# A change to a kernel

A Trainium2 kernel in raw Bass. Each change is traced through the code before it is run; then its result is given, and at the end why.

## The inputs

From the reference program:

~~~python
D_MODEL = 1024
BATCH = 1
SEQ = 256
DEPTH = 1
NORM_EPS = 1e-6
GDN_HEADS = 4
GDN_HEAD_DIM = 128
GDN_WIDTH = GDN_HEADS * GDN_HEAD_DIM
GDN_CONV = 4
GDN_CHUNK = 64
NSA_HEADS = 8
NSA_KV_GROUPS = 2
NSA_GROUP_HEADS = NSA_HEADS // NSA_KV_GROUPS
NSA_HEAD_DIM = 64
NSA_WIDTH = NSA_HEADS * NSA_HEAD_DIM
NSA_KV_WIDTH = NSA_KV_GROUPS * NSA_HEAD_DIM
CMP_BLOCK = 32
CMP_STRIDE = 16
CMP_HIDDEN = 128
SEL_BLOCK = 64
SEL_COUNT = 16
WINDOW = 512
Q_BLOCK = 128
ROPE_THETA = 500000.0
ROPE_DIM = NSA_HEAD_DIM // 4
FORCED_SCORE = 1000.0
NEG_INF = -1e30
FFN_HIDDEN = -(-8 * D_MODEL // (3 * 256)) * 256
IN_SIZES = (3 * GDN_WIDTH, GDN_WIDTH, GDN_HEADS, GDN_HEADS,
            NSA_WIDTH, NSA_KV_WIDTH, NSA_KV_WIDTH, NSA_KV_WIDTH, NSA_KV_WIDTH, NSA_KV_WIDTH, NSA_KV_WIDTH,
            3 * NSA_HEADS, D_MODEL, D_MODEL)
IN_WIDTH = 4 * GDN_WIDTH + 2 * GDN_HEADS + NSA_WIDTH + 6 * NSA_KV_WIDTH + 3 * NSA_HEADS + 2 * D_MODEL
D_MIX = D_MODEL
HEAD_DIM = 64
TOP_K = 2
def setup_inputs(seed=0):
    out = dict(first_inputs(seed))
    for name, value in second_inputs(seed + 1).items():
        if name != "x":
            out[name + "_2"] = value
    return out
def setup_inputs(seed=0):
    import zlib
    import numpy as np
    out = dict(_drawn_inputs(seed))
    spreads = {}
    factors = {'cmp_pos_k': 8.0,
     'cmp_pos_v': 5.399,
     'f_b_in_2': 2.828,
     'f_freq_2': 3.152,
     'norm2_g_2': 3.166,
     'b_group_2': 5.32,
     'b_router_2': 6.145,
     'final_g_2': 2.954}
    for name, (base, spread) in spreads.items():
        noise = np.random.default_rng([zlib.crc32(name.encode()), seed]).standard_normal(out[name].shape)
        drawn = base * np.exp(spread * noise) if base else spread * noise
        out[name] = jnp.asarray(drawn.astype(out[name].dtype))
    for name, factor in factors.items():
        out[name] = (out[name] * factor).astype(out[name].dtype)
    return out
~~~

## The kernel

This version passes the check below. Parts that the changes do not touch are left out, as marked.

~~~python
from contextlib import ExitStack
import concourse.bass as bass
from concourse import mybir
F32 = mybir.dt.float32
I32 = mybir.dt.int32
ALU = mybir.AluOpType
ACT = mybir.ActivationFunctionType
AX_X = mybir.AxisListType.X
P = 128
T = 256
NB = T // P
D = 1024
KT = D // P
H_GDN, DH_GDN = 4, 128
CHUNK = 64
# ... lines 16 to 19 left out
NSA_H, NSA_G, NSA_D = 8, 2, 64
NSA_R = NSA_H // NSA_G
ROPE_HALF = NSA_D // 8
N_HEADS64 = NSA_H + 6 * NSA_G
CMP_BLOCK, CMP_STRIDE = 32, 16
# ... lines 25 to 31 left out
N_EXP, N_GRP, EPG = 32, 4, 8
DE = 512
# ... lines 34 to 37 left out
SLOTS = 6
Q_COLS = D // 4
BANK = 512
# ... lines 41 to 61 left out
N_COLS = C_FIN + KT
R_ALOG, R_DT, R_ONORM = 0, 4, 8
R_FIN1 = R_ONORM + DH_GDN
R_FIN2 = R_FIN1 + D
R_BIAS = R_FIN2 + D
R_IOTA = R_BIAS + N_GRP + N_EXP
R_BIG = R_IOTA + 64
N_ROWS = R_BIG + N_EXP
SHARED = {
# ... lines 71 to 87 left out
    "filter_scalar": [("filt_sin", 3), ("kern_abs_ready", 1), ("kern_odd_ready", 1)],
    "filter_vector": [("arg_ready", 3), ("kern_ready", 1), ("kern_abs_summed", 1), ("kern_split", 1), ("kernF_ready", 1)],
    "mix_tensor": [("four_projected", 2), ("scale_wide", 1), ("four1_made", 4), ("four2_made", 1), ("fo_summed", 1), ("z_turned", 2),
        ("zF_made", 4), ("conv_made", 1), ("hy_summed", 1), ("out2_made", 2)],
    "mix_scalar": [("four_ready", 2), ("scale_ready", 1), ("four1_ready", 4), ("y_fo_ready", 1), ("fo_squared", 1), ("fo_root", 1),
# ... lines 93 to 99 stand in the diff
def since(stage, n):
    return PLACE.get(stage, (stage, 0))[1] + n
class Signals:
    def __init__(self, nc, ctx):
        self.nc, self.ctx, self.known = nc, ctx, {}
# ... lines 105 to 109 left out
def spread(ap, axis, n):
    ap = ap.unsqueeze(axis)
    shape = list(ap.shape)
    shape[axis] = n
    return ap.broadcast_to(shape)
def two_layer_program(nc, dram, dump=None):
    with ExitStack() as ctx:
        sig = Signals(nc, ctx)
        def sb(name, *shape, dt=F32):
            return ctx.enter_context(nc.sbuf_tensor("sb_" + name, [P, *shape], dt))[:]
        ps = ctx.enter_context(nc.psum_tensor("ps", [P, 8, BANK], F32))[:]
        ring = sb("ring", SLOTS, 4096)
        squares = sb("squares", N_SQ, P)
        cols = sb("cols", N_COLS)
        rows = sb("rows", N_ROWS)
        x = sb("x", NB, D)
        hT = sb("hT", KT, T)
# ... lines 127 to 135 left out
        ring_units = ring[:, 4:6, :].rearrange("p s (u n) -> p (s u) n", n=1024)
# ... lines 137 to 164 left out
        ident = sq(IDENT)
# ... lines 166 to 292 left out
        down_part = own[:, 2, 0:Q_COLS]
        acc = ps[:, 4:8, :].rearrange("p q (b n) -> p q b n", b=NB)
        by_quarter = lambda t: t.rearrange("p b (q n) -> p q b n", q=4)
# ... lines 296 to 298 left out
        side_sums = stat[:, 4:8].rearrange("p (b i) -> p b i", b=NB)
        junk = merge[:, :, 1, :]
        pick4 = [own[:, 4, 256 * n:256 * (n + 1)].rearrange("p (b j c) -> p b j c", b=NB, j=4) for n in range(2)]
        pickT = [own[:, 5, 256 * n:256 * (n + 1)].rearrange("p (b t) -> p b t", b=NB) for n in range(2)]
# ... lines 303 to 305 left out
        ITEM_SLOTS = ((4, 5, 3), (1, 0, 2))
        FIRST_SLOTS = (3, 4, 5)
        SPARE_ITEM = 2
        SPARE = ([nsa_flat[:, k * DE:(k + 1) * DE] for k in range(5)] + [raw_flat[:, 1556 + k * DE:1556 + (k + 1) * DE] for k in range(3)],
                 [m_unit[1][:, 0:DE], m_unit[1][:, DE:], m_unit[3][:, 0:DE], m_unit[3][:, DE:], gatedT_flat[:, 0:DE], gatedT_flat[:, DE:],
                  silu_z[:, 0, :], silu_z[:, 1, :]])
        squares_flat = squares.rearrange("p n t -> p (n t)")
# ... lines 313 to 318 stand in the diff
        def item_steps(pe):
            def group(j):
                return slice(CAP * j, CAP * (j + 1))
            def gather(par):
                for b in range(NB):
# ... lines 324 to 327 left out
            def turn(bank, part):
                for c in range(2):
                    m = pe.transpose(ps[:, bank, c * P:(c + 1) * P], part[:, c * P:(c + 1) * P], ident)
# ... lines 331 to 333 left out
            def gate_up(w, tiles=range(KT)):
                for k in tiles:
                    for j in range(4):
                        m = pe.matmul(ps[group(j), 2, 0:256], hgT[:, k, :], w[j // 2][k][:, (j % 2) * 256:(j % 2 + 1) * 256],
                                      start=(k == 0), stop=(k == KT - 1))
                return m
            def turn_products():
                return turn(3, gu_part)
            def turn_picks(par, bank=3, at=256):
                for b in range(NB):
                    m = pe.transpose(ps[:, bank, at + b * P:at + (b + 1) * P], pick4[par][:, b].rearrange("p j c -> p (j c)"), ident)
                return m
            def down(slot, bank=1, pieces=slice(0, 2)):
                w = ring[:, slot, :].rearrange("p (s f q n) -> p s f q n", s=2, f=4, q=4)
                out = ps[:, bank, Q_COLS:2 * Q_COLS].rearrange("p (s n) -> p s n", s=2)
# ... lines 349 to 352 left out
            def down_spare():
                for s in range(2):
                    for f in range(4):
                        for q in range(4):
                            m = pe.matmul(ps[group(q), 1, Q_COLS + s * P:Q_COLS + (s + 1) * P], actT[:, f, :],
                                          SPARE_DOWN[4 * s + f][:, q * P:(q + 1) * P], start=(f == 0), stop=(f == 3))
                return m
            def scatter(par, b, at=slice(0, Q_COLS), stop=False):
                for q in range(4):
                    m = pe.matmul(acc[:, q, b, at], pickT[par][group(q), b, :], down_part[group(q), at],
                                  start=False, stop=stop, skip_group_check=True)
                return m
            return gather, turn_rows, gate_up, turn_products, turn_picks, down, down_spare, scatter
        def item_picks(dve, link, par):
# ... lines 367 to 374 left out
            for b in range(NB):
                at = NB + b
# ... lines 377 to 397 left out
        def arrived(eng, what):
            slot, use = where[what]
            eng.wait_ge(sig(f"slot{slot}_loaded"), 16 * use)
# ... lines 401 to 407 left out
        def _(sp):
            sp.dma_start(x[:, 0, :], dram["x"][:, 0, :]).then_inc(sig("x0_loaded"), 16)
            sp.dma_start(squares[:, IDENT, :], dram["squares"][:, IDENT, :]).then_inc(sig("ident_loaded"), 16)
            sp.dma_start(x[:, 1, :], dram["x"][:, 1, :]).then_inc(sig("x1_loaded"), 16)
            sp.dma_start(cols, dram["cols"]).then_inc(sig("cols_loaded"), 16)
            for n, what in enumerate(stream):
# ... lines 414 to 421 left out
                elif n == 0:
                    sp.dma_start(dst[:, 0:2048], dram["w_in"][0][:, K_LO].rearrange("p k n -> p (k n)")).then_inc(sig("w_in0_loaded"), 16)
# ... lines 424 to 432 left out
                sp.dma_start(dst, src).then_inc(sig(f"slot{slot}_loaded"), 16)
                if n == 2:
                    sp.dma_start(squares[:, 1:, :], dram["squares"][:, 1:, :]).then_inc(sig("squares_loaded"), 16)
                if n == 1:
                    sp.dma_start(rows, dram["rows"]).then_inc(sig("rows_loaded"), 16)
                    sp.dma_start(rope, dram["rope"]).then_inc(sig("nsa_const_loaded"), 16)
                    sp.dma_start(vis, dram["vis"]).then_inc(sig("nsa_const_loaded"), 16)
                    sp.dma_start(cmp_w2, dram["cmp_w2"]).then_inc(sig("nsa_const_loaded"), 16)
                    sp.dma_start(emb, dram["emb"]).then_inc(sig("filter_small_loaded"), 16)
                    sp.dma_start(filt_in, dram["filt_in"]).then_inc(sig("filter_small_loaded"), 16)
                    sp.dma_start(filt_mid, dram["filt_mid"].rearrange("p a n -> p (a n)")).then_inc(sig("filter_small_loaded"), 16)
                    sp.dma_start(w_route, dram["w_route"]).then_inc(sig("mix_const_loaded"), 16)
            sp.wait_ge(sig("o_made"), N_CHUNK)
            for name, dst in (("dft_fwd", own[:, 0, :]), ("dft_par", own[:, 1, 0:2 * T]), ("decay", own[:, 4, :])):
                sp.dma_start(dst, dram[name].rearrange("p a n -> p (a n)")).then_inc(sig("filter_loaded"), 16)
            sp.dma_start(filt_out, dram["filt_out"]).then_inc(sig("filter_loaded"), 16)
            wait_used(sp, ("branch", 0))
            def load_gate_up(n):
                sp.dma_start(ring[:, n % 3, :], dram["w_gu"][n].rearrange("p k h n -> p (k h n)")).then_inc(sig(f"gu{n % 3}_loaded"), 16)
            def load_down(n):
                sp.dma_start(dn_home[n], dram["w_dn"][n].rearrange("p f n -> p (f n)")).then_inc(sig(f"dn{n // 2}_loaded"), 16)
            def load_in2(c):
                slot = IN2_SLOTS[c]
                sp.dma_start(ring[:, slot, :], dram["w_in2"][c].rearrange("p k n -> p (k n)")).then_inc(sig(f"slot{slot}_loaded"), 16)
            load_gate_up(0)
            wait_used(sp, ("branch", 1))
            for name, dst in (("dft_inv", own[:, 2, :]), ("dft_time", own[:, 3, :])):
                sp.dma_start(dst, dram[name].rearrange("p a n -> p (a n)")).then_inc(sig("mix_const_loaded"), 16)
# ... lines 461 to 491 left out
            for half, slot in enumerate(OUT2_SLOTS):
                sp.wait_ge(sig("last_product"), since("last_product", 7))
                sp.dma_start(ring[:, slot, :], dram["w_out2"][half].rearrange("p k n -> p (k n)")).then_inc(sig(f"slot{slot}_loaded"), 16)
            def load_part(par, expert, n, slot, signal=None):
                src = dram["w_exp"][expert].rearrange("p i n -> p (i n)")[:, n * 4096:(n + 1) * 4096] if isinstance(expert, int) \
                    else dram["w_exp"][bass.ds(expert, 1)].rearrange("e p i n -> p (e i n)")[:, n * 4096:(n + 1) * 4096]
                sp.dma_start(ring[:, slot, :], src).then_inc(sig(signal or f"item{par}_{n}_loaded"), 16)
            def load_item(par, expert, parts=range(3)):
                for n in parts:
                    if n == 0:
                        sp.wait_ge(sig("item_gu_made"), expert - 1)
                    if n == 2:
                        sp.wait_ge(sig("item_down_made"), expert - 1)
                    load_part(par, expert, n, ITEM_SLOTS[par][n])
            def load_spare(n, first, end, to):
                src = dram["w_exp"][SPARE_ITEM].rearrange("p i n -> p (i n)")[:, n * 4096 + first * DE:n * 4096 + end * DE]
                sp.dma_start(to, src).then_inc(sig("spare_loaded"), 16)
            sp.wait_ge(sig("u2_projected"), 6)
            for n, slot in enumerate(FIRST_SLOTS):
                load_part(0, 0, n, slot, "first_down_loaded" if n == 2 else None)
            load_part(1, 1, 0, ITEM_SLOTS[1][0])
            sp.wait_ge(sig("prod_ready"), since("prod_ready", 1))
            load_spare(0, 0, 5, nsa_flat[:, 0:5 * DE])
            load_spare(0, 5, 8, raw_flat[:, 1556:1556 + 3 * DE])
            load_spare(1, 4, 6, gatedT_flat)
            gate = dram["w_exp"][EXTRA_ITEM].rearrange("p i n -> p (i n)")
# ... lines 518 to 520 left out
            for n in range(3):
                sp.dma_start(GATE_HOMES[n], gate[:, 2 * n * DE:2 * (n + 1) * DE]).then_inc(sig("extra_loaded"), 16)
# ... lines 523 to 525 left out
            for n in range(3, 5):
                sp.dma_start(GATE_HOMES[n], gate[:, (n + 3) * DE:(n + 4) * DE]).then_inc(sig("extra_loaded"), 16)
            sp.wait_ge(sig("out2_made"), since("out2_made", 2))
            load_part(1, 1, 1, ITEM_SLOTS[1][1])
            load_part(1, 1, 2, ITEM_SLOTS[1][2])
            load_spare(1, 6, 8, silu_z.rearrange("p b n -> p (b n)"))
            down = dram["w_exp"][SPARE_ITEM].rearrange("p i n -> p (i n)")[:, 8192:12288]
            for n, to in enumerate(SPARE_DOWN[4:], 4):
# ... lines 534 to 539 stand in the diff
            sp.wait_ge(sig("item_gu_made"), 2)
            load_item(1, EXTRA_ITEM, (1,))
            load_part(1, EXTRA_ITEM + 2, 0, ITEM_SLOTS[1][0])
            load_item(1, EXTRA_ITEM, (2,))
            load_item(0, 4, (1,))
            sp.wait_ge(sig("item_gu_made"), 4)
            load_item(1, EXTRA_ITEM + 2, (1, 2))
            load_item(0, 6)
# ... lines 548 to 558 stand in the diff
                  .then_inc(sig(f"last_down{i}_loaded"), 16)
            sp.wait_ge(sig("table_ready"), since("table_ready", 1))
            sp.wait_ge(sig("last_down_made"), 2)
            n_over = sp.value_load(table_i[0:1, 16:17], min_val=0, max_val=16)
            with sp.If(n_over > 0):
                with sp.Fori(0, n_over) as i:
                    sp.wait_ge(sig("over_next"), i + 1)
                    expert = sp.value_load(table_i[0:1, bass.ds(i, 1)], min_val=0, max_val=N_EXP - 1)
                    for n, slot in enumerate(ITEM_SLOTS[0]):
                        sp.dma_start(ring[:, slot, :], dram["w_exp"][bass.ds(expert, 1)].rearrange("e p i n -> p (e i n)")[:, n * 4096:(n + 1) * 4096])\
                          .then_inc(sig("over_loaded"), 16)
            for half in range(2):
                for b, signal in ((1, "out_vector"), (0, "out_scalar")):
                    at = slice(half * BANK, (half + 1) * BANK)
                    sp.wait_ge(sig(signal), half + 1)
                    sp.dma_start(dram["out"][:, b, at], x[:, b, at]).then_inc(sig("out_stored"), 16)
            sp.wait_ge(sig("out_stored"), 16 * 2 * NB)
        @block.gpsimd
        def _(pool):
# ... lines 578 to 580 left out
            for t in (inv, invT):
                for r in DIAGONAL:
                    pool.tensor_copy(t[r].rearrange("p b h n -> p (b h) n"), spread(ident[r, r], 1, NB * H_GDN)).then_inc(sig("inverse_started"), 1)
# ... lines 584 to 587 left out
        def _(pe):
            def transposes(bank, sources, signal):
                for n, s in enumerate(sources):
                    m = pe.transpose(ps[:, bank, n * P:(n + 1) * P], s, ident)
# ... lines 592 to 597 left out
            def project_block(c, b):
                w = arrived(pe, ("w_in", c)).rearrange("p (k n) -> p k n", n=BANK)
                width = 288 if c == 6 else BANK
# ... lines 601 to 603 left out
                for k in range(KT):
# ... lines 605 to 611 left out
            for b in range(NB):
                pe.wait_ge(sig(f"x{b}_loaded"), 16)
# ... lines 614 to 712 left out
            def attention_step(t):
                if t == 0:
                    pe.wait_ge(sig("roped"), since("roped", 1))
                    for s in range(2):
                        for g in range(NSA_G):
                            for b in range(NB):
                                for l2 in range(2):
                                    at = (2 * s + g) * P + b * CHUNK
# ... lines 721 to 748 left out
                elif t == 4:
                    pe.wait_ge(sig("kv_cmp_ready"), since("kv_cmp_ready", 1))
                    for b in range(NB):
                        for r in range(NSA_R):
                            at = (b * NSA_R + r) * NSA_G * CMP_STRIDE
# ... lines 754 to 957 left out
            def gate_up(n):
                w, s, done = gu_weights(n), gu_sums(n), 3 * (n - 1)
                main, p2, p5, p3 = (made_half(n, j) for j in range(4))
                pe.wait_ge(sig(f"gu{n % 3}_loaded"), 16 * (n // 3 + 1))
# ... lines 962 to 979 left out
            def down(n, order):
# ... lines 981 to 983 left out
                pe.wait_ge(sig(f"dn{n // 2}_loaded"), 32 if n < N_FC - 1 else 16)
# ... lines 985 to 999 left out
            def mix_weights(slot):
                pe.wait_ge(sig(f"slot{slot}_loaded"), 16 * (len(stream) // 4 + 1 if slot < 4 else 1))
# ... lines 1002 to 1061 left out
            for ct in range(NHT):
                at = ps[:, ct // 2, (ct % 2) * T:(ct % 2 + 1) * T]
# ... lines 1064 to 1084 left out
            project_mixed([(0, 0), (0, 1)], range(NHT, KT), y_fo, True, False)
# ... lines 1086 to 1091 left out
            project_mixed([(1, 0)], range(NHT, KT), y_fo, True, False)
            pe.wait_ge(sig("hy_squared"), since("hy_squared", 1))
            for half in range(2):
                m = pe.matmul(ps[:, 2 + half, :], sq(SAME), y_sq_hy[:, half * BANK:(half + 1) * BANK], start=True, stop=True)
            m.then_inc(sig("hy_summed"), 1)
            project_mixed([(1, 1)], range(NHT, KT), y_fo, True, False)
# ... lines 1098 to 1110 left out
            for b in range(NB):
                if b == 0:
                    pe.wait_ge(sig("h4_scalar"), 2)
                else:
                    pe.wait_ge(sig("h4_ready"), since("h4_ready", 2))
                for k in range(KT):
                    m = pe.matmul(ps[:, 4, b * n:(b + 1) * n], hT[:, k, b * P:(b + 1) * P], w_route[:, k, :], start=(k == 0), stop=(k == KT - 1))
# ... lines 1118 to 1124 stand in the diff
            pe.matmul(ps[:, 3, 32:64], sq(RANK), chosen[:, 1, :], start=False, stop=True)
            pe.matmul(ps[:, 3, 64:96], sq(ONES), chosen[:, 0, :], start=True, stop=False)
# ... lines 1127 to 1133 stand in the diff
            pe.wait_ge(sig("rows_part_ready"), 1)
            turn_item_rows(0).then_inc(sig("item_rows_turned"), 1)
            def item(par, n, tiles, gu_loaded, down_slot, down_loaded, first=False):
                pe.wait_ge(sig("hg_ready"), n + 1)
                for name, count in gu_loaded:
                    pe.wait_ge(sig(name), count)
                item_gate_up(tiles).then_inc(sig("item_gu_made"), 1)
                pe.wait_ge(sig("picked"), n + 2)
                gather(1 - par).then_inc(sig("gathered"), 1)
                pe.wait_ge(sig("gu_part_ready"), n + 1)
                if not first:
                    pe.wait_ge(sig("pickT_ready"), n)
                turn_products()
                turn_picks(par).then_inc(sig("gate_up_turned"), 1)
# ... lines 1148 to 1154 left out
                pe.wait_ge(sig("act_ready"), n + 1)
                pe.wait_ge(sig("hg_ready"), n + 2)
                pe.wait_ge(sig(down_loaded[0]), down_loaded[1])
                (spare_down() if down_slot is None else item_down(down_slot)).then_inc(sig("item_down_made"), 1)
            def to_tokens(par, n, b):
                pe.wait_ge(sig("pickT_ready"), n + 1)
                pe.wait_ge(sig("down_out"), n + 1)
                scatter(par, b)
            def ring_item(par, n, half):
                turn = half if par == 0 else half + 1
                down_turn = half - 1 if par == 0 else half + 1
                gate_turn = turn if par == 0 or isinstance(half, int) else half
# ... lines 1167 to 1184 stand in the diff
                    item_down(ITEM_SLOTS[par][2], 1 - i, slice(i, i + 1)).then_inc(sig("last_down_made"), 1)
                for i in range(2):
# ... lines 1187 to 1193 stand in the diff
            item(0, SPARE_ITEM, SPARE, [("spare_loaded", 96)], None, ("spare_down_loaded", 80))
            item(1, EXTRA_ITEM, [EXTRA_GATE, gate_up_tiles(ITEM_SLOTS[1])[1]], [("extra_loaded", 16 * len(GATE_HOMES)), ("item1_1_loaded", 32)],
                 ITEM_SLOTS[1][2], ("item1_2_loaded", 32))
            with pe.Fori(0, N_EXP // 2 - 3) as i:
# ... lines 1198 to 1203 left out
            with pe.If(n_over > 0):
                with pe.Fori(0, n_over) as i:
# ... lines 1206 to 1211 left out
                    item_gate_up(gate_up_tiles(ITEM_SLOTS[0])).then_inc(sig("over_tensor"), 1)
                    pe.wait_ge(sig("over_vector"), 6 * i + 4)
                    turn_products()
                    turn_picks(0).then_inc(sig("over_tensor"), 1)
                    pe.wait_ge(sig("over_vector"), 6 * i + 5)
                    item_down(ITEM_SLOTS[0][2]).then_inc(sig("over_tensor"), 1)
# ... lines 1218 to 1221 left out
        def _(act):
# ... lines 1223 to 1226 left out
            for b in range(NB):
                act.wait_ge(sig(f"x{b}_loaded"), 16)
                act.activation(merge[:, b, 1, :], x[:, b, :], ACT.Square, accum_out=stat[:, b:b + 1]).then_inc(sig("x_squared"), 1)
# ... lines 1230 to 1234 left out
            for c in IN_BLOCKS:
                for j, after in enumerate((1, 3, 5)):
# ... lines 1237 to 1248 left out
            act.activation(qkT_sq.rearrange("p c t -> p (c t)"), convT[:, 0:8, :].rearrange("p c t -> p (c t)"),
                           ACT.Square).then_inc(sig("qk_squared"), 1)
# ... lines 1251 to 1260 left out
            act.activation(small[:, 64:68], rows[:, R_ALOG:R_ALOG + 4], ACT.Exp).then_inc(sig("softplus_ready"), 1)
# ... lines 1262 to 1264 left out
            def merge_gates(first, end):
                for n in range(first, end):
                    branch, half, b = (n - 8) // 4, (n - 8) // 2 % 2, n % 2
                    columns_out(n, merge[:, b, branch, half * BANK:(half + 1) * BANK], ACT.Sigmoid).then_inc(sig("projected_out"), 1)
# ... lines 1269 to 1307 left out
            def job_exp(q):
                nk = (JOBS[q][0] + 1) * P
                act.wait_ge(sig("maxima_ready"), q + 1)
                for h in range(4):
                    p = probs[q % 2][:, h * nk:(h + 1) * nk]
                    ins = act.activation(p, p, ACT.Exp, bias=soft[:, 4 * q + h:4 * q + h + 1], scale=float(NSA_D) ** -0.5,
                                         accum_out=soft[:, 32 + 4 * q + h:33 + 4 * q + h])
# ... lines 1315 to 1333 left out
            act.activation(o_sq, o_gdn, ACT.Square).then_inc(sig("o_squared"), 1)
# ... lines 1335 to 1355 left out
            def x2_square(b):
                act.wait_ge(sig("x2_summed"), since("x2_summed", 2 * b + 2))
                act.activation(merge[:, 1, 1, :], x[:, b, :], ACT.Square, accum_out=stat[:, b:b + 1]).then_inc(sig("x2_squared"), 1)
# ... lines 1359 to 1383 left out
            for src, ready, total in ((x[:, 0, :], 1, 0), (x[:, 1, :], 2, 1), (merge[:, 0, 0, :], 3, 4), (merge[:, 1, 0, :], 4, 5)):
# ... lines 1385 to 1387 left out
                act.activation(merge[:, 1, 1, :], src, ACT.Square, accum_out=stat[:, total:total + 1]).then_inc(sig("x3_squared"), 1)
# ... lines 1389 to 1408 left out
            act.activation(y_sq_fo, y_fo.rearrange("p c t -> p (c t)"), ACT.Square).then_inc(sig("fo_squared"), 1)
# ... lines 1410 to 1418 left out
            act.activation(y_sq_hy, y_hy.rearrange("p c t -> p (c t)"), ACT.Square).then_inc(sig("hy_squared"), 1)
# ... lines 1420 to 1423 left out
            for b in range(NB):
                act.wait_ge(sig("x4_summed"), b + 1)
                ins = act.activation(merge[:, b, 0, :], x[:, b, :], ACT.Square, accum_out=stat[:, b:b + 1])
# ... lines 1427 to 1437 left out
            for b in range(NB):
                act.activation(xn[:, b, :], x[:, b, :], ACT.Copy, scale=stat[:, b:b + 1]).then_inc(sig("xn_ready"), 1)
# ... lines 1440 to 1446 left out
            def item_out(n, last=False):
                act.wait_ge(sig("item_gu_made"), n + 1)
                act.activation(gu_part, ps[:, 2, 0:256], ACT.Copy).then_inc(sig("gu_part_ready"), 1)
                if not last:
                    rows_part_out(n + 1)
                act.wait_ge(sig("gate_up_turned"), n + 1)
                silu_gate().then_inc(sig("silu_g_ready"), 1)
                if not last:
                    act.wait_ge(sig("item_down_made"), n + 1)
                    act.activation(down_part, ps[:, 1, Q_COLS:2 * Q_COLS], ACT.Copy).then_inc(sig("down_out"), 1)
# ... lines 1457 to 1463 left out
            item_out(N_EXP - 1, last=True)
            with act.If(n_over > 0):
                with act.Fori(0, n_over) as i:
                    act.wait_ge(sig("over_tensor"), 6 * i + 4)
# ... lines 1468 to 1480 stand in the diff
            act.wait_ge(sig("last_scale_ready"), 1)
            act.wait_ge(sig("last_gained"), 2)
            for half in range(2):
                part = x[:, 0, half * BANK:(half + 1) * BANK]
                act.activation(part, part, ACT.Copy, scale=stat[:, 0:1]).then_inc(sig("out_scalar"), 1)
        @block.vector
        def _(dve):
            link = chain(dve, "dve_chain")
            rows_scaled = [0]
            def turned_out(first, signal_in, signal_out, gains):
                for n in range(4):
                    b, half = n // 2, n % 2
                    dve.wait_ge(sig(signal_in), since(signal_in, n + 1))
                    dve.tensor_tensor(hT[:, 4 * half:4 * half + 4, b * P:(b + 1) * P],
                                      ps[:, first + n, :].rearrange("p (k t) -> p k t", t=P),
                                      spread(cols[:, gains + 4 * half:gains + 4 * half + 4], 2, P), ALU.mult)\
# ... lines 1497 to 1510 left out
            for half in range(2):
                ks = slice(4 * half, 4 * half + 4)
# ... lines 1513 to 1572 left out
            for c in IN_BLOCKS:
# ... lines 1574 to 1580 left out
                one, two, three = (as_home(c, part) for part in in_part)
# ... lines 1582 to 1609 left out
                dve.tensor_tensor(in_home(c, 0, 1), two, bank(3), ALU.add).then_inc(sig("blocks_summed"), 1)
# ... lines 1611 to 1615 left out
            dve.tensor_tensor(sp_y, ctl[:, :, 28:32], spread(rows[:, R_DT:R_DT + 4], 1, NB), ALU.add).then_inc(sig("y_ready"), 1)
# ... lines 1617 to 1782 left out
            for c in range(N_CHUNK):
# ... lines 1784 to 1786 left out
                if c < N_CHUNK - 1:
# ... lines 1788 to 1790 left out
                    for h in range(H_GDN):
# ... lines 1792 to 1794 left out
                        else:
                            last = exp_gc[:, b, h, r.stop - 1:r.stop]
# ... lines 1797 to 1826 left out
            def x2_sum(b, half):
                at = slice(half * BANK, (half + 1) * BANK)
                dve.wait_ge(sig("w_out_made"), 2 * b + half + 1)
                dve.tensor_tensor(x[:, b, at], x[:, b, at], ps[:, 4 + 2 * b + half, :], ALU.add).then_inc(sig("x2_summed"), 1)
# ... lines 1831 to 1869 left out
            def gate_sums(n, j):
                w, s = gu_weights(n), gu_sums(n)
                gate_lo, gate_hi, up_lo, up_hi = w[:, K_LO, 0, :], w[:, K_HI, 0, :], w[:, K_LO, 1, :], w[:, K_HI, 1, :]
                if j == 0:
                    dve.wait_ge(sig(f"gu{n % 3}_loaded"), 16 * (n // 3 + 1))
# ... lines 1875 to 1898 left out
            def down_sums(n, j):
                w, ws, g, gs = dn_weights(n), dn_sums(n), gated[n], gated_sums(n)
                if j == 0:
                    dve.wait_ge(sig(f"dn{n // 2}_loaded"), 32 if n < N_FC - 1 else 16)
# ... lines 1903 to 1930 left out
            for n in range(1, N_FC):
# ... lines 1932 to 1934 left out
                one, two, three = (gu_part_of(n, j) for j in range(3))
# ... lines 1936 to 1950 left out
                dve.tensor_tensor(two, two, p3, ALU.add).then_inc(sig("gate_summed"), 1)
# ... lines 1952 to 1984 left out
            def x3_gained(b):
                dve.wait_ge(sig("x3_step"), 2)
                dve.tensor_tensor(merge[:, b, 0, :], x[:, b, :], rows[:, R_FIN1:R_FIN1 + D], ALU.mult).then_inc(sig("x3_step"), 1)
# ... lines 1988 to 2100 left out
            dve.wait_ge(sig("logits_made"), since("logits_made", 1))
# ... lines 2102 to 2130 left out
            dve.wait_ge(sig("ranks_made"), since("ranks_made", 1))
# ... lines 2132 to 2162 left out
            def rows_out():
                return dve.tensor_tensor(hgT.rearrange("p (j c) s -> p c j s", j=4), by_tile(ps[:, 1, 0:256]),
                                         spread(cols[:, C_N2:C_N2 + KT].rearrange("p (j c) -> p c j", j=4), 3, CAP), ALU.mult)
            def activation_out():
                return dve.tensor_tensor(actT.rearrange("p (h c) s -> p c h s", h=2),
                                         silu_g.rearrange("p (c h s) -> p c h s", c=2, h=2), by_tile(ps[:, 3, 0:256])[:, :, 2:4, :], ALU.mult)
            def weights_out(par):
                return dve.tensor_copy(pickT[par].rearrange("p b t -> p (b t)"), ps[:, 3, 256:512])
            def item_rows_out(n):
                dve.wait_ge(sig("item_rows_turned"), n + 1)
                rows_out().then_inc(sig("hg_ready"), 1)
            def item_vector(par, n, picks=True):
                dve.wait_ge(sig("silu_g_ready"), n + 1)
                activation_out().then_inc(sig("act_ready"), 1)
                weights_out(par).then_inc(sig("pickT_ready"), 1)
# ... lines 2178 to 2200 left out
                for par in range(2):
                    item_vector(par, 2 * i + 2 + par)
            item_vector(0, N_EXP - 2, picks=False)
            def part_out(i):
                at = slice(i * P, (i + 1) * P)
# ... lines 2206 to 2221 stand in the diff
                    over_link.n = i * PICK_LINKS + N_EXP * PICK_LINKS
                    item_picks(dve, over_link, 0).then_inc(sig("over_vector"), 1)
                    dve.wait_ge(sig("over_tensor"), 6 * i + 1)
                    dve.tensor_copy(rows_part, ps[:, 0, 0:256]).then_inc(sig("over_vector"), 1)
# ... lines 2226 to 2232 left out
                    dve.wait_ge(sig("over_tensor"), 6 * i + 5)
                    dve.tensor_copy(down_part, ps[:, 1, Q_COLS:2 * Q_COLS]).then_inc(sig("over_vector"), 1)
                    dve.wait_ge(sig("over_tensor"), 6 * i + 6)
                    dve.sem_inc(sig("over_next"), 1)
# ... lines 2237 to 2248 stand in the diff
            dve.reciprocal(stat[:, 0:NB], stat[:, 0:NB]).then_inc(sig("last_scale_ready"), 1)
            dve.wait_ge(sig("last_scale_ready"), 1)
            dve.wait_ge(sig("last_gained"), 2)
            for half in range(2):
                part = x[:, 1, half * BANK:(half + 1) * BANK]
                dve.tensor_scalar(part, part, stat[:, 1:2], None, ALU.mult).then_inc(sig("out_vector"), 1)
def _constants(np):
# ... lines 2256 to 2262 left out
    for n in range(N_LEVEL):
        b = 1 << n
        mask = (i[:, None] // (2 * b) == i[None, :] // (2 * b)) & (i[:, None] // b % 2 == 0) & (i[None, :] // b % 2 == 1)
        for half in range(2):
            r = slice(CHUNK * half, CHUNK * (half + 1))
# ... lines 2268 to 2271 left out
    for j in range(2):
        s = slice(j * NSA_D, (j + 1) * NSA_D)
# ... lines 2274 to 2290 left out
    both = np.concatenate([np.cos(wt), np.sin(wt)], 1) / np.sqrt(T * NSA_D)
# ... lines 2292 to 2313 left out
def _layout(np, x):
    f = lambda n: np.asarray(x[n], np.float32)
    feat = lambda v: v.reshape(-1, P).T
    tiles = lambda w: w.reshape(w.shape[0] // P, P, w.shape[1]).transpose(1, 0, 2)
# ... lines 2318 to 2362 left out
def kernel(**inputs):
# ... lines 2364 to 2368 left out
    dram = {k: nc.dram_tensor(k, a.shape, F32, kind="ExternalInput").ap() for k, a in arrays.items()}
    dram["out"] = nc.dram_tensor("out", (P, NB, D), F32, kind="ExternalOutput").ap()
# ... lines 2371 to 2373 left out
~~~

## The check

Each version is built for the chip and then run in the instruction-level simulator with its race detector on. The run must end, and the outputs must be finite and agree with the reference within bounds. A version can fail by a data race, a semaphore race, a deadlock, NaN or inf, wrong values, a read of memory that it has not written, or a refusal by the build. The simulator fills memory that was never written with NaN and refuses most reads of bytes that still belong to an earlier tile. The race detector takes semaphore waits and drains, with what follows from them, as order. Queue order serves between TensorE's matmuls and transposes, except in the row-tile case below; on another engine it does not order a compute instruction's write after an earlier compute instruction's read, whatever the distance. It also counts as data races, when nothing orders them, two engines on one PSUM bank and 32-partition quadrant, reads included; two matmuls from different row tiles of one tiling mode into one bank and quadrant; and two Pool instructions in which different Q7 cores both read or both write the same 16 partitions, the cores being counted from each operand's start partition. A wait on an engine's compute instruction covers its earlier compute instructions. Most reads of SBUF or PSUM bytes last written under another tensor's name are refused, padding included.

## Change 1, to the kernel above

~~~diff
--- before.py
+++ after.py
@@ -93,7 +93,7 @@
         ("z_tok_ready", 2), ("zF_ready", 4), ("hy_squared", 1), ("hy_root", 2)],
     "mix_vector": [("scale_spread", 1), ("z_ready", 1), ("fo_mean", 1), ("fo_normed", 1), ("prod_ready", 1), ("y_hy_ready", 1), ("hy_mean", 2),
         ("hy_normed", 4)],
-    "route_tensor": [("logits_made", 1), ("ranks_made", 1)],
+    "route_tensor": [("logits_made", 1), ("x_taken", 1), ("ranks_made", 1)],
     "route_vector": [("logits_read", 1), ("chosen_ready", 1), ("ex_ready", 1), ("table_ready", 1)],
 }
 PLACE = {stage: (name, sum(n for _, n in stages[:i])) for name, stages in SHARED.items() for i, (stage, _) in enumerate(stages)}
@@ -313,6 +313,9 @@
         GATE_HOMES = [misc, rows[:, R_FIN1:R_FIN1 + D], squares_flat[:, CUM * P:(CUM + 8) * P], squares_flat[:, (CUM + 8) * P:N_SQ * P], own[:, 2, BANK:]]
         EXTRA_GATE = [home[:, n * DE:(n + 1) * DE] for home in GATE_HOMES for n in range(home.shape[1] // DE)]
         EXTRA_ITEM = 3
+        LAST = N_EXP - 1
+        x_flat = x.rearrange("p b n -> p (b n)")
+        LAST_UP = [x_flat[:, k * DE:(k + 1) * DE] for k in range(4)] + [ring[:, ITEM_SLOTS[1][1], k * DE:(k + 1) * DE] for k in range(4, KT)]
         SPARE_DOWN = [hT_flat[:, k * BANK:(k + 1) * BANK] for k in range(4)] + [own[:, 0, BANK:], own[:, 1, BANK:], own[:, 3, 0:BANK], own[:, 5, BANK:]]
         def gate_up_tiles(slots):
             return [[ring[:, slot, k * DE:(k + 1) * DE] for k in range(KT)] for slot in slots[0:2]]
@@ -534,6 +537,10 @@
                 sp.dma_start(to, down[:, n * BANK:(n + 1) * BANK]).then_inc(sig("spare_down_loaded"), 16)
             sp.wait_ge(sig("logits_made"), since("logits_made", 1))
             sp.dma_start(hT_flat, down[:, 0:4 * BANK]).then_inc(sig("spare_down_loaded"), 16)
+            sp.wait_ge(sig("x_taken"), since("x_taken", 1))
+            sp.wait_ge(sig("xn_ready"), NB)
+            last = dram["w_exp"][LAST].rearrange("p i n -> p (i n)")
+            sp.dma_start(x_flat, last[:, 4096:4096 + 4 * DE]).then_inc(sig("last_up0_loaded"), 16)
             sp.wait_ge(sig("item_gu_made"), 1)
             load_part(0, 4, 2, ITEM_SLOTS[0][2])
             load_part(0, 4, 0, ITEM_SLOTS[0][0])
@@ -548,11 +555,10 @@
             with sp.Fori(0, (N_EXP - 8) // 2) as i:
                 for k in range(2):
                     load_item(1 - k, 2 * i + 7 + k)
-            last = dram["w_exp"][N_EXP - 1].rearrange("p i n -> p (i n)")
-            load_item(1, N_EXP - 1, (0,))
-            for i in range(4):
-                sp.dma_start(ring[:, ITEM_SLOTS[1][1], i * 1024:(i + 1) * 1024], last[:, 4096 + i * 1024:4096 + (i + 1) * 1024])\
-                  .then_inc(sig(f"last_up{i}_loaded"), 16)
+            load_item(1, LAST, (0,))
+            for i in range(1, 3):
+                at = slice((i + 1) * 1024, (i + 2) * 1024)
+                sp.dma_start(ring[:, ITEM_SLOTS[1][1], at], last[:, 4096:8192][:, at]).then_inc(sig(f"last_up{i}_loaded"), 16)
             sp.wait_ge(sig("item_down_made"), N_EXP - 2)
             for i in range(2):
                 sp.dma_start(ring[:, ITEM_SLOTS[1][2], i * 2048:(i + 1) * 2048], last[:, 8192 + i * 2048:8192 + (i + 1) * 2048])\
@@ -1118,7 +1124,8 @@
             m.then_inc(sig("logits_made"), 1)
             pe.wait_ge(sig("logits_read"), since("logits_read", 1))
             for q in range(4):
-                pe.matmul(ps[:, 4 + q, :], ident, x[:, :, q * Q_COLS:(q + 1) * Q_COLS], start=True, stop=False, skip_group_check=True)
+                m = pe.matmul(ps[:, 4 + q, :], ident, x[:, :, q * Q_COLS:(q + 1) * Q_COLS], start=True, stop=False, skip_group_check=True)
+            m.then_inc(sig("x_taken"), 1)
             pe.wait_ge(sig("chosen_ready"), since("chosen_ready", 1))
             pe.matmul(ps[:, 3, 0:32], sq(RANK), chosen[:, 0, :], start=True, stop=True)
             pe.matmul(ps[:, 3, 32:64], sq(ONES), chosen[:, 0, :], start=True, stop=False)
@@ -1127,7 +1134,7 @@
             pe.matmul(ps[:, 3, 64:96], sq(ONES), chosen[:, 1, :], start=False, stop=True).then_inc(sig("ranks_made"), 1)
             gather, turn_item_rows, item_gate_up, turn_products, turn_picks, item_down, spare_down, scatter = item_steps(pe)
             for n in range(2):
-                pe.matmul(ps[:, 2, :], ident, x[:, :, 0:Q_COLS], start=True, stop=True)
+                pe.matmul(ps[:, 2, :], ident, rows[:, R_FIN2:R_FIN2 + BANK], start=True, stop=True)
             pe.wait_ge(sig("rows_picked"), 1)
             pe.wait_ge(sig("xn_ready"), NB)
             gather(0).then_inc(sig("gathered"), 1)
@@ -1167,18 +1174,19 @@
                 item(par, n, gate_up_tiles(ITEM_SLOTS[par]), [(f"item{par}_0_loaded", 16 * gate_turn), (f"item{par}_1_loaded", 16 * turn)],
                      ITEM_SLOTS[par][2], (f"item{par}_2_loaded", 16 * down_turn))
             def last_item(par, n):
+                pe.wait_ge(sig("hg_ready"), n + 1)
+                pe.wait_ge(sig(f"item{par}_0_loaded"), 16 * (n // 2))
+                w = [gate_up_tiles(ITEM_SLOTS[par])[0], LAST_UP]
+                for i, tiles in enumerate((range(4), range(4, 6), range(6, KT))):
+                    pe.wait_ge(sig(f"last_up{i}_loaded"), 16)
+                    m = item_gate_up(w, tiles)
+                m.then_inc(sig("item_gu_made"), 1)
+                pe.wait_ge(sig("gu_part_ready"), n + 1)
+                pe.wait_ge(sig("pickT_ready"), n)
+                turn_products().then_inc(sig("gate_up_turned"), 1)
                 for b in range(NB):
                     to_tokens(1 - par, n - 1, b)
-                pe.wait_ge(sig("hg_ready"), n + 1)
                 turn_picks(par, 0, 0).then_inc(sig("last_picks_turned"), 1)
-                pe.wait_ge(sig(f"item{par}_0_loaded"), 16 * (n // 2))
-                w = gate_up_tiles(ITEM_SLOTS[par])
-                for i in range(4):
-                    pe.wait_ge(sig(f"last_up{i}_loaded"), 16)
-                    m = item_gate_up(w, range(2 * i, 2 * i + 2))
-                m.then_inc(sig("item_gu_made"), 1)
-                pe.wait_ge(sig("gu_part_ready"), n + 1)
-                turn_products().then_inc(sig("gate_up_turned"), 1)
                 pe.wait_ge(sig("act_ready"), n + 1)
                 for i in range(2):
                     pe.wait_ge(sig(f"last_down{i}_loaded"), 16)
@@ -1187,7 +1195,7 @@
                     pe.wait_ge(sig("last_part_ready"), i + 1)
                     for b in range(NB):
                         m = scatter(par, b, slice(i * P, (i + 1) * P), True)
-                m.then_inc(sig("last_scattered"), 1)
+                    m.then_inc(sig("last_scattered"), 1)
             item(0, 0, gate_up_tiles(FIRST_SLOTS), [("item0_0_loaded", 16), ("item0_1_loaded", 16)], FIRST_SLOTS[2],
                  ("first_down_loaded", 16), first=True)
             ring_item(1, 1, 0)
@@ -1468,13 +1476,11 @@
                     silu_gate().then_inc(sig("over_scalar"), 1)
                 act.wait_ge(sig("over_done"), 1)
             act.activation(stat[:, 14:15], cols[:, C_EPS:C_EPS + 1], ACT.Sqrt)
-            act.wait_ge(sig("last_scattered"), 1)
-            for side in range(2):
-                two = slice(2 * side, 2 * side + 2)
-                if side:
-                    act.wait_ge(sig("last_gained"), 1)
+            for i in range(2):
+                at = slice(i * P, (i + 1) * P)
+                act.wait_ge(sig("last_scattered"), i + 1)
                 for b in range(NB):
-                    act.activation(by_quarter(junk)[:, two, b, :], acc[:, two, b, :], ACT.Square, accum_out=side_sums[:, b, side:side + 1])\
+                    act.activation(by_quarter(junk)[:, :, b, at], acc[:, :, b, at], ACT.Square, accum_out=side_sums[:, b, i:i + 1])\
                        .then_inc(sig("last_squared"), 1)
             act.wait_ge(sig("row_mean"), 3)
             act.activation(stat[:, 0:NB], stat[:, 0:NB], ACT.Sqrt, bias=cols[:, C_EPS:C_EPS + 1], scale=1.0 / D).then_inc(sig("row_root"), 1)
@@ -2206,16 +2212,16 @@
                 dve.wait_ge(sig("last_down_made"), i + 1)
                 dve.tensor_copy(down_part[:, at], ps[:, 1 - i, Q_COLS + i * P:Q_COLS + (i + 1) * P]).then_inc(sig("last_part_ready"), 1)
             n_over = dve.value_load(table_i[0:1, 16:17], min_val=0, max_val=16)
+            dve.wait_ge(sig("silu_g_ready"), N_EXP)
+            activation_out().then_inc(sig("act_ready"), 1)
             dve.wait_ge(sig("last_picks_turned"), 1)
             dve.tensor_copy(pickT[1].rearrange("p b t -> p (b t)"), ps[:, 0, 0:256])
-            dve.wait_ge(sig("silu_g_ready"), N_EXP)
-            activation_out().then_inc(sig("act_ready"), 1)
             part_out(0)
             part_out(1)
             dve.wait_ge(sig("picked"), N_EXP)
             over_link = Links()
             with dve.If(n_over > 0):
-                dve.wait_ge(sig("last_scattered"), 1)
+                dve.wait_ge(sig("last_scattered"), 2)
                 link(dve.tensor_copy(slots_of, slots_beyond))
                 dve.sem_inc(sig("over_next"), 1)
                 with dve.Fori(0, n_over) as i:
@@ -2237,12 +2243,10 @@
                     dve.wait_ge(sig("over_next"), i + 2)
                 dve.sem_inc(sig("over_done"), 1)
             gains = rows[:, R_FIN2:R_FIN2 + D].rearrange("p (q n) -> p q n", q=4)
-            dve.wait_ge(sig("last_scattered"), 1)
-            for side in (1, 0):
-                two = slice(2 * side, 2 * side + 2)
-                if side == 0:
-                    dve.wait_ge(sig("last_squared"), 2)
-                dve.tensor_tensor(by_quarter(x)[:, two], acc[:, two], spread(gains[:, two], 2, NB), ALU.mult).then_inc(sig("last_gained"), 1)
+            for i in range(2):
+                at = slice(i * P, (i + 1) * P)
+                dve.wait_ge(sig("last_scattered"), i + 1)
+                dve.tensor_tensor(by_quarter(x)[:, :, :, at], acc[:, :, :, at], spread(gains[:, :, at], 2, NB), ALU.mult).then_inc(sig("last_gained"), 1)
             dve.wait_ge(sig("last_squared"), 4)
             dve.tensor_reduce(stat[:, 0:NB], side_sums, AX_X, ALU.add).then_inc(sig("row_mean"), 1)
             dve.wait_ge(sig("row_root"), 5)
~~~

### Trace

1. Hunks in order.
 - `SHARED`: `x_taken` is inserted in `route_tensor` between `logits_made` and `ranks_made`.
 - Setup: `LAST` = 31, `x_flat`, and `LAST_UP` (four 512-wide tiles in `x`, four in `ring` slot `ITEM_SLOTS[1][1]` = 0).
 - SP: after `x_taken` and `xn_ready`, a DMA of 2048 columns into `x`, on `last_up0_loaded`.
 - SP end: slot 0 receives only columns 2048 to 4096, on `last_up1` and `last_up2`.
 - PE routing: the last identity matmul over `x` increments `x_taken`; the two bank 2 filler matmuls now read `rows[:, R_FIN2:R_FIN2 + BANK]`.
 - `last_item`: gate/up and `turn_products` move ahead of the scatter of item 30 and `turn_picks`. `last_scattered` is incremented once per `i`, twice in all.
 - ACT tail: squares split by column half across all four acc banks; the `last_gained` wait between sides is gone.
 - DVE: `activation_out` moves before the copy of `pickT[1]`; the overflow waits for `last_scattered` 2; the gains split by column half, without the `last_squared` 2 wait.

2. Does the shared count still hold? `since` sums the stages in order, so `logits_made` is 1, `x_taken` 2, `ranks_made` 3. PE issues the three in that order, and the DVE wait on `since("ranks_made", 1)` moves with the table. The count agrees.

3. Is `x` free when the DMA overwrites it? The last PE readers are the four identity matmuls, and `x_taken` sits on the last. Matmuls complete in program order as the Trainium skill states for TensorE, so it covers all four. The last ACT readers are the Square before and the two `xn` copies, covered by `xn_ready` reaching NB = 2. The later bank 2 fillers no longer read `x`, which is why their operand changed. `DVE` lines 2102 to 2162 are left out, so any read of `x` there cannot be judged. The new filler operand is 512 fp32 columns within R_FIN2's 1024; `GATE_HOMES` overwrites only R_FIN1. The operand is legal SBUF moving data.

4. Is the last item's up weight complete? `x` takes source columns 4096 to 6144, tiles k = 0 to 3. Slot 0: `i` = 1 gives at = 2048:3072, tiles 4 and 5; `i` = 2 gives 3072:4096, tiles 6 and 7. PE's ranges are `range(4)`, `range(4, 6)`, `range(6, KT)` with waits on `last_up0`, 1, 2. The pieces match. `x` is written again only by the gains, after `last_scattered`, which is later than those matmuls.

5. Can the reordered `last_item` (par 1, n = 31) deadlock? PE needs `hg_ready` 32, fed from item 30's row turn. It increments `item_gu_made` to 32; ACT, having finished item 30 with `down_out` 31, copies `gu_part`. PE waits `pickT_ready` 31 from `item_vector(0, 30)`, turns products, and signals `gate_up_turned` 32. ACT then does `silu_gate`; DVE takes `silu_g_ready` 32 and does `activation_out`. PE separately scatters item 30 and signals `last_picks_turned`. No cycle appears. Bank 3 is also free for the turn: `pickT_ready` 31 follows both of DVE's bank 3 reads of item 30.

6. What did the old DVE order protect? `turn_picks(par, 0, 0)` puts the picks in bank 0, columns 0 to 255, and DVE reads them with `dve.tensor_copy(pickT[1]..., ps[:, 0, 0:256])`. PE then does `pe.wait_ge(sig("act_ready"), n + 1)` and `item_down(ITEM_SLOTS[par][2], 1 - i, slice(i, i + 1))`.
 For `i` = 0 the output is bank 1; for `i` = 1 it is bank 0, in columns from `Q_COLS` up.
 Formerly `act_ready` 32 came from an instruction after the copy, so it covered the copy. Now `activation_out().then_inc(sig("act_ready"), 1)` comes before it.
 Is anything else between? PE waits only `last_down0_loaded` and `last_down1_loaded`, both SP DMAs that depend on `item_down_made` 30, not on this copy. `last_part_ready` is waited after both down pieces.
 So DVE's read of bank 0 and PE's write of bank 0 in the same quadrants have no order. Different columns do not help: the collision is by bank and quadrant. This is one fault.

7. Scatter against the readers in the tail. `acc = ps[:, 4:8, :]` with b and n inside each bank, so `acc[:, :, b, at]` touches banks 4, 5, 6 and 7 for every `at`.
 After `i` = 0 PE increments `last_scattered` to 1 and goes on, once `last_part_ready` is 2, to scatter columns 128 to 255 into the same four banks. ACT at `last_scattered` 1 squares columns 0 to 127 in those banks; DVE at 1 multiplies them.
 Does PE wait for either? `last_part_ready` 2 comes from `part_out(1)`, which precedes the gains on DVE and says nothing of ACT. PE's writes are unordered with both engines' reads.

8. ACT against DVE. Formerly ACT took banks 4, 5 while DVE took 6, 7, and `last_gained` 1 and `last_squared` 2 made them swap. Both waits went. For `i` = 1, both wake at `last_scattered` 2 and both read banks 4 to 7 over all partitions. The waits that remain on these two signals, `last_squared` 4 and `last_gained` 2, follow both reads. A read pair of two engines in one bank and quadrant counts as a race, and the Trainium skill gives ScalarE-read with VectorE-read as a measured collision.

9. The rest of the tail: four `last_squared` increments serve the wait for 4; `side_sums` indices 0 and 1 are both filled per b; the two `last_gained` increments serve the final waits. The values would be sound. The overflow wait for 2 matches the two increments.

10. Weighing: three unordered bank sharings, all in the last item. Met first is the bank 0 pair of step 6, then the PE scatter against ACT and DVE reads, then ACT against DVE. The last is missing order on every schedule, and the pairs sit close in time. No hang, bad shape or unwritten read was found ahead of them. The forecast is a data race on PSUM banks.

Verdict before the run: it fails with a data race (chance of passing: 3 in 100).

### Result

The version failed with a data race.

~~~text
PsumBankConflict: PSUM bank conflict (core 0): PE WRITE(ps) and the earlier DVE READ(ps) both use PSUM bank 0, partitions 0-31, and nothing orders them: the earlier instruction is DVE instruction #1224 and engine PE is only synchronized with DVE instructions through #1223.
Prior Instruction I-5505 : DVE TensorCopy wait:S[last_picks_turned]>=1 out=[dt.float32@sb_own_set+5376:[[6144, 128], [1, 256]]] in=[dt.float32@ps_set:[[4096, 128], [1, 256]]] 
Current Instruction I-3390 :  PE Matmult wait:S[last_down1_loaded]>=16 out=[dt.float32@ps_set+384:[[4096, 32], [1, 128]]] in=[dt.float32@sb_ring_set+10240:[[24576, 128], [1, 128]], dt.float32@sb_own_set+4992:[[6144, 128], [1, 32]]] start_tensor_calc=True stop_tensor_calc=False tile_size=(128, 32) tile_position=(0, 0) 
~~~

## Trying a fix

Step 6 found it: DVE #1224 copies bank 0; PE, synchronized through #1223 (`activation_out`), writes `ps_set+384`. Only `item_down` `i` = 1 needs the copy's signal. Steps 7 and 8 name the same slip: `acc` readers need both scatters finished, then ACT and DVE on different banks.

~~~diff
--- before.py
+++ after.py
@@ -1191,4 +1191,6 @@
                 for i in range(2):
                     pe.wait_ge(sig(f"last_down{i}_loaded"), 16)
+                    if i:
+                        pe.wait_ge(sig("pickT_ready"), n + 1)
                     item_down(ITEM_SLOTS[par][2], 1 - i, slice(i, i + 1)).then_inc(sig("last_down_made"), 1)
                 for i in range(2):
@@ -1477,9 +1479,11 @@
                 act.wait_ge(sig("over_done"), 1)
             act.activation(stat[:, 14:15], cols[:, C_EPS:C_EPS + 1], ACT.Sqrt)
-            for i in range(2):
-                at = slice(i * P, (i + 1) * P)
-                act.wait_ge(sig("last_scattered"), i + 1)
+            act.wait_ge(sig("last_scattered"), 2)
+            for side in range(2):
+                two = slice(2 * side, 2 * side + 2)
+                if side:
+                    act.wait_ge(sig("last_gained"), 1)
                 for b in range(NB):
-                    act.activation(by_quarter(junk)[:, :, b, at], acc[:, :, b, at], ACT.Square, accum_out=side_sums[:, b, i:i + 1])\
+                    act.activation(by_quarter(junk)[:, two, b, :], acc[:, two, b, :], ACT.Square, accum_out=side_sums[:, b, side:side + 1])\
                        .then_inc(sig("last_squared"), 1)
             act.wait_ge(sig("row_mean"), 3)
@@ -2216,5 +2220,5 @@
             activation_out().then_inc(sig("act_ready"), 1)
             dve.wait_ge(sig("last_picks_turned"), 1)
-            dve.tensor_copy(pickT[1].rearrange("p b t -> p (b t)"), ps[:, 0, 0:256])
+            dve.tensor_copy(pickT[1].rearrange("p b t -> p (b t)"), ps[:, 0, 0:256]).then_inc(sig("pickT_ready"), 1)
             part_out(0)
             part_out(1)
@@ -2244,8 +2248,10 @@
                 dve.sem_inc(sig("over_done"), 1)
             gains = rows[:, R_FIN2:R_FIN2 + D].rearrange("p (q n) -> p q n", q=4)
-            for i in range(2):
-                at = slice(i * P, (i + 1) * P)
-                dve.wait_ge(sig("last_scattered"), i + 1)
-                dve.tensor_tensor(by_quarter(x)[:, :, :, at], acc[:, :, :, at], spread(gains[:, :, at], 2, NB), ALU.mult).then_inc(sig("last_gained"), 1)
+            dve.wait_ge(sig("last_scattered"), 2)
+            for side in (1, 0):
+                two = slice(2 * side, 2 * side + 2)
+                if side == 0:
+                    dve.wait_ge(sig("last_squared"), 2)
+                dve.tensor_tensor(by_quarter(x)[:, two], acc[:, two], spread(gains[:, two], 2, NB), ALU.mult).then_inc(sig("last_gained"), 1)
             dve.wait_ge(sig("last_squared"), 4)
             dve.tensor_reduce(stat[:, 0:NB], side_sums, AX_X, ALU.add).then_inc(sig("row_mean"), 1)
~~~

The bank 0 copy raises `pickT_ready` from 31 to 32 before the second down piece. Both readers wait for `last_scattered` 2 and swap bank pairs through `last_gained` 1 and `last_squared` 2. PE waits for neither reader, so the overflow path, which precedes them, cannot deadlock. The main risks are a left-out use of `pickT_ready` and a fault in `x` reuse; both look small. Chance of passing: 87 in 100.

The patched version passed the check.

The pass confirms the order for bank 0 and that the tail as patched runs clean in the simulator; the patched version was not run on a chip. The patch cures the fault but gives up reading the first column half before the second scatter. The tail's hunks were not tested alone. The last scatters also read `pickT[1]`, but they do not need the copy's own signal: `part_out` follows the copy on DVE, so their wait on `last_part_ready` covers it. Moving the copy back before `activation_out` would also order bank 0.

## Why change 1 failed

The rule comes from the check's text: two engines on one PSUM bank and quadrant, unordered, are a race even in different columns. In the passing kernel the copy of the picks came before `activation_out`, so `act_ready` covered it.

A chip would be at risk too: the Trainium skill's PSUM page measures a TensorE write meeting a VectorE read there as `PSUM_COLLISION`, with wrong data read. Whether the two overlap in time is not run.

The trace in hindsight. The forecast was right, and step 6 decided it. One sentence of step 4 is false: the gains are not the only later writes of `x`, since the final scalings on ACT and DVE write it too. They come after the gains, so the conclusion of step 4 stands.

Steps 7 and 8 name two further faults. The check stopped before either, so neither was reached, but the code supports both. The patched version removes them together with the first one: both readers wait for the second `last_scattered` and then swap bank pairs. Its pass does not show them one by one.

The patched version keeps the early load into `x` and the reordered `last_item`, which settles the doubts of steps 3 to 5 for the simulator. Step 3 rested in part on left-out DVE lines.

To carry over. When an instruction that carries a semaphore increment is moved ahead of another on its engine, list what the increment used to cover. Check each PSUM access that drops out against the accesses of the engines that wait on it, reads included, to the same bank and quadrant, whatever the columns. Check each dropped SBUF access against their accesses to the same bytes where one of the two writes. Each such pair needs another order.
